# A change to a kernel

A Trainium2 kernel in raw Bass. Each change is traced through the code before it is run; then its result is given, and at the end why.

## The inputs

From the reference program:

~~~python
D_MODEL = 1024
BATCH = 1
SEQ = 256
DEPTH = 1
CHUNK = 64
EPS = 1e-6
RWKV_HEAD = 64
RWKV_HEADS = 8
RWKV_WIDTH = RWKV_HEADS * RWKV_HEAD
DECAY_LORA = 64
ICLR_LORA = 64
GATE_LORA = 128
GN_EPS = 64e-5
MLSTM_HEADS = 4
MLSTM_DK = 64
MLSTM_DV = 128
MLSTM_QK = MLSTM_HEADS * MLSTM_DK
MLSTM_WIDTH = MLSTM_HEADS * MLSTM_DV
CONV_WIDTH = 4
GATE_SOFTCAP = 15.0
MIX_WIDTH = RWKV_WIDTH + MLSTM_WIDTH
RWKV_COLS = 3 * RWKV_WIDTH + DECAY_LORA + ICLR_LORA + GATE_LORA
MLSTM_COLS = 2 * MLSTM_QK + 2 * MLSTM_WIDTH + 2 * MLSTM_HEADS
IN_COLS = RWKV_COLS + MLSTM_COLS
N_GROUPS = 4
EXPERTS_PER_GROUP = 8
N_EXPERTS = N_GROUPS * EXPERTS_PER_GROUP
TOP_K = 2
D_EXPERT = 256
DEPTH_2 = 2
N_EVEN = (DEPTH_2 + 1) // 2
N_ODD = DEPTH_2 // 2
GLA_HEADS = 4
GLA_DK = 64
GLA_DV = 128
GLA_RANK = 16
GLA_TAU = 16.0
GLA_CHUNK = 64
GLA_QK = GLA_HEADS * GLA_DK
GLA_V = GLA_HEADS * GLA_DV
SWA_HEADS = 8
SWA_KV_HEADS = 2
SWA_HEAD_DIM = 64
SWA_GROUP = SWA_HEADS // SWA_KV_HEADS
WINDOW = 128
def setup_inputs(seed=0):
    out = dict(first_inputs(seed))
    for name, value in second_inputs(seed + 1).items():
        if name != "x":
            out[name + "_2"] = value
    return out
def setup_inputs(seed=0):
    import zlib
    import numpy as np
    out = dict(_drawn_inputs(seed))
    spreads = {}
    factors = {'ada_b': 4.535,
     'mix_norm_w': 8.0,
     'rwkv_w_up': 25.304,
     'rwkv_k_k': 200.0,
     'rwkv_k_a': 4.478,
     'rwkv_gn_w': 64.0,
     'rwkv_gn_b': 200.0,
     'mlstm_conv_b': 200.0,
     'mlstm_i_b': 64.0,
     'mlstm_hn_w': 64.0,
     'ffn_norm_w': 34.528,
     'moe_b_group': 64.0,
     'moe_b_router': 64.0,
     'final_norm_w': 2.718,
     'gla_b_gate_2': 8.0,
     'gla_norm_w_2': 23.933,
     'attn_sinks_2': 200.0,
     'rwkv_w0': 8.0,
     'mlstm_conv_w': 8.0,
     'mlstm_f_b': 8.0,
     'ada_b_2': 2.956,
     'rel_bias_2': 20.594,
     'pool_scale_2': 5.947}
    for name, (base, spread) in spreads.items():
        noise = np.random.default_rng([zlib.crc32(name.encode()), seed]).standard_normal(out[name].shape)
        drawn = base * np.exp(spread * noise) if base else spread * noise
        out[name] = __import__('jax').numpy.asarray(drawn.astype(out[name].dtype))
    for name, factor in factors.items():
        out[name] = (out[name] * factor).astype(out[name].dtype)
    return out
~~~

## The kernel

This version passes the check below. Parts that the changes do not touch are left out, as marked.

~~~python
from contextlib import ExitStack
import concourse.bass as bass
from concourse import mybir
F32 = mybir.dt.float32
BF16 = mybir.dt.bfloat16
F32R = mybir.dt.float32r
I32 = mybir.dt.int32
ALU = mybir.AluOpType
ACT = mybir.ActivationFunctionType
AX_X = mybir.AxisListType.X
P = 128
D = 1024
SEQ = 256
# ... lines 14 to 24 left out
SLOT = 2048
RING = 8
CAP = 15.0
NG, EG = 4, 8
# ... lines 29 to 48 stand in the diff
    "z.rstd0": 1, "z.rstd1": 2, "c.sig": 1, "n.sq0": 1, "n.sq1": 2, "n.a": 6, "w.col7": 1, "w.col8": 2,
# ... lines 50 to 58 left out
    48, "m.s": 50, "w.shift": 23, "r.sq": 2, "w.mod": 27, "r.kmod": 6, "r.scan": 10, "r.pend": 13, "r.bh": 14,
# ... lines 60 to 66 stand in the diff
    "l0.vh": 6, "l0.v": 8, "l0.x0": 12, "pn.ss0": 1, "pn.xn0": 2, "l0.x1": 16, "pn.ss1": 3, "pn.xn1": 4,
    "pn.mod": 4, "pn.vh": 6, "pn.v": 8, "pp.h": 10, "pp.x0": 15, "l1.ss0": 1, "l1.xn0": 2, "pp.x1": 19,
    "l1.ss1": 3, "l1.xn1": 4, "l1.mod": 4, "l1.vh": 6, "l1.v": 8, "l1.x0": 12, "z.ss0": 1, "z.out0": 2,
    "l1.x1": 16, "z.ss1": 3, "z.out1": 4, "n.t": 4, "w.prm": 1, "w.if": 2, "m.bc": 1, "m.sc0": 2, "m.sc1": 3,
    "m.num": 4, "r.n2": 1, "r.wa": 2, "r.vt": 3, "r.bonus": 4, "r.bt": 5, "r.kt": 6, "o.t": 8, "q.t": 4,
    "e.lgt": 1, "e.rt": 2, "e.rank": 3, "bn.t": 4, "bg.lr": 1, "bg.z": 2, "bg.at0": 3, "bg.tr": 5, "bg.ds": 6, "bg.o": 7, "bs.s0": 1,
    "bs.pt0": 7, "bs.o": 13, "l0.t": 4, "pn.t": 4, "pp.mm": 4, "l1.t": 4,
}
class Counter:
    def __init__(self, eng, sem, n=0):
        self.eng, self.sem, self.n = eng, sem, n
    def link(self, ins):
        self.n += 1
        ins.then_inc(self.sem, 1)
        self.eng.wait_ge(self.sem, self.n)
    def mark(self, ins):
        self.n += 1
        ins.then_inc(self.sem, 1)
    def at(self, name):
        assert STEP[name] == self.n, (name, self.n)
def program(nc, A, out):
    ctx = ExitStack()
    with ctx:
        def sb(name, shape, dt=F32):
            return ctx.enter_context(nc.sbuf_tensor(name, shape, dt))
        def sem(name):
            return ctx.enter_context(nc.semaphore(name))
        ps = ctx.enter_context(nc.psum_tensor("ps", [P, 8, 512], F32))
# ... lines 95 to 103 left out
        ring, ring_lo = sb_twice("ring", [P, RING, SLOT])
        macc, macc_r = sb_twice("macc", [P, 3, D])
        gate1, gate1_r = sb_twice("gate1", [P, 2, D])
        KB = 256
        arena, arena_r = sb_twice("arena", [P, 91 * KB])
        def area(kb, words):
            return arena[:, int(kb * KB):int(kb * KB) + words]
# ... lines 111 to 132 left out
        grk = hT[:, :, :].rearrange("p k t -> p (k t)").rearrange("p (g h s) -> p g h s", g=4, h=4)
# ... lines 134 to 148 stand in the diff
        ccol = sb("ccol", [P, 16])
        csig = sb("csig", [P, 16])
        adab_c = sb("adab_c", [P, 6, 8])
        norm_c = sb("norm_c", [P, 2, 8])
# ... lines 153 to 163 stand in the diff
        mrow = arena[0:64, 14 * KB:20 * KB].rearrange("p (i t) -> p i t", i=6)
        sel4 = arena[0:4, 20 * KB:22 * KB].rearrange("p (h n) -> p h n", h=4)
        v = {s: sem("v_" + s) for s in "c n w m r i s p y o q e f bn bp bg bs bo l0 pn pp l1 z".split()}
        a = {s: sem("a_" + s) for s in "c n w m r i s o q e f bn bp bg bs bo l0 pn l1 z".split()}
        g = {s: sem("g_" + s) for s in "c n m r y q f bn bp bg l0 pn pp l1 z".split()}
        t = {s: sem("t_" + s) for s in "n w m r i o q e bn bg bs bo l0 pn pp l1".split()}
        ring_in = [sem(f"ring_in{i}") for i in range(RING)]
# ... lines 171 to 181 left out
        lw, cum, av, pcum, pinv, kn, kx, sq, kmod, bh, kh, bend, kend, rkp = (tmp(i) for i in range(14))
# ... lines 183 to 216 left out
        gate2 = area(20, 4 * D).rearrange("p (m n) -> p m n", m=4)
        mod2 = area(36, 4 * 32).rearrange("p (m n) -> p m n", m=4)
# ... lines 219 to 233 left out
        at = area(54, 1024).rearrange("p (a h t) -> p a h t", a=TT, h=4)
# ... lines 235 to 247 left out
        PAD = 16
        hp = area(0, 8 * 272).rearrange("p (k t) -> p k t", k=KT)
        hp_tok = hp[:, :, PAD:]
        pa = area(9, 8 * 272).rearrange("p (k t) -> p k t", k=KT)
# ... lines 252 to 258 stand in the diff
        frl = area(16, 1024).rearrange("p (a n) -> p a n", a=TT)
# ... lines 260 to 262 left out
        mlp_hi = [area_r(kb, SLOT) for kb in (0, 8, 40, 48, 56, 64, 72, 80)]
# ... lines 264 to 270 stand in the diff
        rt_in, par2_in, bias_out, bias_in, nrm_in, pool_in = (
            sem(n) for n in ("rt_in", "par2_in", "bias_out", "bias_in", "nrm_in", "pool_in"))
        t_gather, t_gu, t_turn, t_dn, t_scatter, t_fin, a_hg, a_silu, a_y, v_sel, v_act, v_hg, v_turn, v_ye, v_ada2, v_fin = (
            sem(n) for n in ("t_gather", "t_gu", "t_turn", "t_dn", "t_scatter", "t_fin", "a_hg", "a_silu", "a_y", "v_sel", "v_act",
                             "v_hg", "v_turn", "v_ye", "v_ada2", "v_fin"))
        ring2 = [sem(f"ring2_{i}") for i in range(RING)]
# ... lines 277 to 284 stand in the diff
        scratch_d = nc.dram_tensor("bias_rows", (SWA_H, P * 384), F32, kind="Internal").ap()
# ... lines 286 to 344 left out
        bs_bank = (2, 3, 4, 5, 7, 6)
# ... lines 346 to 350 left out
        stream = [("ada", n) for n in range(8)]
# ... lines 352 to 370 left out
        def a_norm(act, st, shift, scale, after=None, between=None, meanwhile=None, out=hT, hi=None):
# ... lines 372 to 410 left out
        def v_residual_norm(dve, c, st, gate, base, ready, nst, shift, scale, mod=None, out=hT):
            cn = Counter(dve, v[nst])
            for tt in range(TT):
                v_residual(dve, c, st, gate, base, tt, ready)
                v_mean(dve, cn, nst, tt)
                v_xn(dve, cn, nst, tt)
            v_norm_out(dve, cn, nst, shift, scale, mod, out)
        def v_norm(dve, st, shift, scale, mod=None, meanwhile=None):
# ... lines 419 to 426 left out
        def v_norm_out(dve, c, st, shift, scale, mod=None, out=hT):
            if mod:
                mod(c)
            c.at(st + ".mod")
            for k in (0, 1, 4, 5):
                dve.wait_ge(t[st], k // 2 + 1)
                c.link(nc.vector.tensor_scalar(out[:, k, :], ps[:, k // 2, 256 * (k % 2):256 * (k % 2) + 256],
                                               scale[:, k:k + 1], shift[:, k:k + 1], ALU.mult, ALU.add))
                if k == 1:
                    c.at(st + ".vh")
            c.at(st + ".v")
# ... lines 438 to 453 left out
        def trailing(eng, lo, x, hi):
            return eng.tensor_tensor(lo, x, hi.bitcast(F32), ALU.subtract)
        def t_norm(pe, st, tiles=False, after=None):
# ... lines 457 to 527 left out
        def sp_tail(sp):
# ... lines 529 to 541 left out
            sp.dma_start(nrm_b, A["final_norm_w"].rearrange("(o n) -> o n", o=1).to_broadcast([P, D])).then_inc(nrm_in, 16)
# ... lines 543 to 549 stand in the diff
# ... lines 550 to 563 left out
# ... lines 564 to 573 stand in the diff
                if i == RING:
                    sp.wait_ge(t_dn, 2 * NI)
# ... lines 576 to 591 left out
            sp.wait_ge(t_fd, 16)
            sp.dma_start(poolw[:, :, :, :], A["pool_w_2"][0].rearrange("g (r p) n -> p g r n", p=P)).then_inc(pool_in, 16)
            sp.dma_start(psc_b, A["pool_scale_2"].to_broadcast([P, D])).then_inc(pool_in, 16)
# ... lines 595 to 601 stand in the diff
                sp.dma_start(out[0, P * tt:P * tt + P, :], x_sb[:, tt, :]).then_inc(s_out, 16)
            sp.wait_ge(s_out, 32)
        def w1_in(sp, layer, m, j, r):
            s_ = 4 * (j % 2) + r
# ... lines 606 to 609 left out
        def w2_in(eng, layer, m, j, r):
            s_ = 4 * (j % 2) + 2 + r
# ... lines 612 to 627 left out
        def _(sp):
# ... lines 629 to 631 left out
            for i, (kind, n) in enumerate(stream):
                if i >= RING:
                    k0, n0 = stream[i - RING]
# ... lines 635 to 639 left out
                if kind == "ada":
                    vec, q = n // 4, n % 4
                    src = A["ada_w"][0].rearrange("(p t) n -> p t n", t=8)[:, 2 * q:2 * q + 2, vec * D:(vec + 1) * D]
                    sp.dma_start(dst.rearrange("p (t n) -> p t n", t=2), src).then_inc(ring_in[i % RING], 16)
                else:
                    src = A["w_in"][0].rearrange("(p t) n -> p t n", t=8)[:, :, 256 * n:256 * n + 256]
                    sp.dma_start(dst.rearrange("p (t n) -> p t n", t=8), src).then_inc(ring_in[i % RING], 16)
            sp.wait_ge(t_ada, 5)
# ... lines 648 to 667 stand in the diff
# ... lines 668 to 674 left out
# ... lines 675 to 681 stand in the diff
            k(nc.gpsimd.memset(w_if[:, :, :], 0.0))
# ... lines 683 to 774 left out
# ... lines 775 to 781 stand in the diff
# ... lines 782 to 788 left out
            cf, cn = Counter(pool, g["f"]), Counter(pool, g["bn"])
# ... lines 790 to 808 left out
            for q in range(3):
                pool.wait_ge(a["bs"], STEP[f"bs.hi{q}"])
                c.link(trailing(nc.gpsimd, ring_lo[:, (9 + q) % RING, :], ring[:, (9 + q) % RING, :], out_hi[q]))
# ... lines 812 to 825 stand in the diff
                c.link(nc.gpsimd.memset(buf[:, :, 0:PAD], 0.0))
            c.at("pp.zero")
            pool.wait_ge(v["pn"], STEP["pn.v"])
            pool.wait_ge(a["pn"], STEP["pn.a"])
            window_sum(c, nc.gpsimd, pa, hp, 0, 2, 1)
            pool.wait_ge(v["bo"], STEP["bo.len"])
# ... lines 832 to 834 left out
# ... lines 835 to 841 stand in the diff
        def a_mlp_loop(act, layer):
            def squares(m, j, tt, first=False):
                n = 16 * layer + 4 * m + 2 * j + tt + 1
                act.wait_ge(t_up, n)
# ... lines 846 to 868 left out
        def a_w1_hi(act, layer, m, j, parts=(0, 1)):
            for r in parts:
                s_ = 4 * (j % 2) + r
                act.wait_ge(mlp_in[s_], ring2_n[s_] + 64 * layer + 16 * (m + j // 2) + 16)
                nc.scalar.copy(mlp_hi[s_], ring[:, s_, :]).then_inc(a_w1, 1)
        def a_hT_hi(act, st, hi, half):
            act.wait_ge(v[st], STEP[st + (".vh", ".v")[half]])
            k = 4 * half
            nc.scalar.copy(hi[:, k:k + 4, :], hT[:, k:k + 4, :]).then_inc(a_hi, 1)
        def v_hT_lo(dve, st, hi, n):
# ... lines 879 to 888 stand in the diff
            if not (isinstance(m, int) and m == 0 and j == 0):
                dve.wait_ge(t_fd, n - 2)
            src = ps[:, 6 + tt, :].rearrange("p (f n) -> p f n", f=4)
            nc.vector.tensor_copy(fact_hi[:, tt], src).then_inc(v_fact_t, 1)
            dve.wait_ge(v_fact_t, 2 * n - 1)
            trailing(nc.vector, fact_lo[:, tt], src, fact_hi[:, tt]).then_inc(v_fact_t, 1)
        def v_w2_lo(dve, layer, m, j):
            for r in range(2):
                s_ = 4 * (j % 2) + 2 + r
# ... lines 898 to 925 stand in the diff
            with dve.Fori(0, 3) as m:
# ... lines 927 to 930 left out
# ... lines 931 to 937 stand in the diff
                s0 = 4 * (j % 2)
                if not first:
                    pe.wait_ge(a_fact, 32 * layer + 8 * m + 4 * j + 2 * tt - 2)
                for k in range(KT):
# ... lines 942 to 948 stand in the diff
                ins.then_inc(t_up, 1)
            def turn(m, j, tt, first=False):
                pe.wait_ge(a_fact, 32 * layer + 8 * m + 4 * j + 2 * tt + 2)
# ... lines 952 to 986 left out
# ... lines 987 to 994 stand in the diff
# ... lines 995 to 1200 left out
            act.wait_ge(t["bg"], STEP["bg.tr"])
# ... lines 1202 to 1207 stand in the diff
            def out_hi_copy(q):
                act.wait_ge(ring2[(9 + q) % RING], 32)
                c.link(nc.scalar.copy(out_hi[q], ring[:, (9 + q) % RING, :]))
                c.at(f"bs.hi{q}")
            def exp_part(part):
                act.wait_ge(v["bs"], STEP[f"bs.sub{part}"])
                s_ = sc[:, :, P * part:P + 2 * P * part]
# ... lines 1215 to 1253 left out
        def _(dve):
# ... lines 1255 to 1606 left out
            def gathered(p, part):
                dve.wait_ge(t_gather, 4 * p + 2 * part + 2)
                for i in range(2):
                    k = 4 * part + 2 + i
                    ins = nc.vector.tensor_scalar(hT[:, k, :], ps[:, 7, 256 * i:256 * i + 256], mod_c[:, 3, k:k + 1],
# ... lines 1612 to 1623 stand in the diff
                    if 2 * q + r == 0:
                        ins = nc.vector.tensor_scalar(acc, w, cc, None, ALU.mult)
                    else:
# ... lines 1627 to 1638 stand in the diff
                else:
                    nc.vector.tensor_copy(gate2[:, m, 512 * (part - 1):512 * part], ps[:, bank, :]).then_inc(v_fin, 1)
# ... lines 1641 to 1650 left out
            for part in range(2):
                gathered(0, part)
# ... lines 1653 to 1667 stand in the diff
# ... lines 1668 to 1672 left out
# ... lines 1673 to 1704 stand in the diff
                                                      ALU.mult, ALU.mult))
                c.at(f"f.n{tt}")
            cn = Counter(dve, v["bn"])
# ... lines 1708 to 1715 left out
            v_xn(dve, cn, "bn", 0)
# ... lines 1717 to 1730 stand in the diff
# ... lines 1731 to 1733 left out
# ... lines 1734 to 1745 stand in the diff
# ... lines 1746 to 1764 left out
            for tt in range(TT):
                ov = og[:, tt, :].rearrange("p (h n) -> p h n", h=4)
                c.link(nc.vector.tensor_tensor(ov, ov, small[:, 8 + 4 * tt:12 + 4 * tt].unsqueeze(2).to_broadcast([P, 4, P]), ALU.mult))
# ... lines 1768 to 1773 stand in the diff
            def under_maximum(o, s_, n):
# ... lines 1775 to 1812 left out
            c.at("bo.lo")
# ... lines 1814 to 1826 stand in the diff
# ... lines 1827 to 1834 left out
            dve.wait_ge(g["pp"], STEP["pp.g"])
# ... lines 1836 to 1852 stand in the diff
            dve.wait_ge(nrm_in, 32)
            for tt in range(TT):
                v_residual(dve, c, "l1", gate2[:, 3, :], 0, tt, lambda j: dve.wait_ge(t_fd, 31 + j // 2))
# ... lines 1856 to 1861 left out
        def _(pe):
# ... lines 1863 to 2151 left out
            def down(i):
# ... lines 2153 to 2159 left out
                for f in range(2):
                    moe_landed(pe, i, 4 + f)
                    for h in range(2):
                        for j in range(QE):
                            rows = slice(CAPQ * j, CAPQ * j + CAPQ)
                            ins = nc.tensor.matmul(ps[rows, 6 + h, :], tb[:, P * f + CAPQ * j:P * f + CAPQ * j + CAPQ],
                                                   down_w[:, f, j, 512 * h:512 * h + 512], start=f == 0, stop=f == 1,
                                                   skip_group_check=True)
                    ins.then_inc(t_dn, 1)
            def scatter(i):
                pe.wait_ge(a_y, i + 1)
                pe.wait_ge(v_ye, i + 1)
                for tt in range(TT):
                    for h in range(2):
                        ins = nc.tensor.matmul(ps[:, 2 * tt + h, :], tb[:, 256 + P * tt:256 + P * tt + P],
# ... lines 2175 to 2185 stand in the diff
                    ins = nc.tensor.matmul(ps[:, bank, :], ones[:, :], accs[2][:, 512 * (part - 1):512 * part],
                                           start=True, stop=True)
                ins.then_inc(t_fin, 1)
            maccs = [macc[:, vec, :] for vec in range(3)]
            for part in range(2):
                gather(0, part)
            for i in range(NI):
                m = MOD_DONE.get(i)
# ... lines 2194 to 2221 stand in the diff
            pe.wait_ge(a["bn"], STEP["bn.a"])
            pe.wait_ge(par2_in, 16 * 16)
            def projection(i):
# ... lines 2225 to 2229 left out
                bank = bin_bank(i)
# ... lines 2231 to 2253 left out
            c.mark(ins)
# ... lines 2255 to 2260 stand in the diff
                tok = slice(P * tt, P * tt + P)
# ... lines 2262 to 2271 left out
            c.at("bg.tr")
# ... lines 2273 to 2278 stand in the diff
                    ins = nc.tensor.matmul(ps[:, ds_bank[ch], 256 * i:256 * i + 256], ket[rows, tt, P * i:P * i + P],
# ... lines 2280 to 2285 left out
            for tt in range(TT):
                for i in range(2):
# ... lines 2288 to 2291 left out
                    for h in (2 * i, 2 * i + 1):
                        ins = nc.tensor.matmul(ps[:, tt, P * h:P * h + P], at[:, tt, h, :], vg[:, tt, P * h:P * h + P],
                                               start=False, stop=True, skip_group_check=True)
# ... lines 2295 to 2306 stand in the diff
                                           start=True, stop=True)
# ... lines 2308 to 2338 left out
            for j in range(4):
                for k in range(KT):
                    if j == 0 and k % 2 == 0:
                        pe.wait_ge(v["bo"], k // 2 + 1)
                    cols = slice(D * (k % 2) + 512 * (j % 2), D * (k % 2) + 512 * (j % 2) + 512)
# ... lines 2344 to 2346 left out
# ... lines 2347 to 2358 stand in the diff
# ... lines 2359 to 2393 left out
    arrays, A = {}, {}
# ... lines 2395 to 2397 left out
        A[name] = nc.dram_tensor(f"in_{name}_dram", a.shape, _mybir.dt.from_np(a.dtype), kind="ExternalInput").ap()
# ... lines 2399 to 2402 left out
~~~

## The check

Each version is built for the chip and then run in the instruction-level simulator with its race detector on. The run must end, and the outputs must be finite and agree with the reference within bounds. A version can fail by a data race, a semaphore race, a deadlock, NaN or inf, wrong values, a read of memory that it has not written, or a refusal by the build. The simulator fills memory that was never written with NaN and refuses most reads of bytes that still belong to an earlier tile.

## Change 1, to the kernel above

~~~diff
--- before.py
+++ after.py
@@ -29,20 +29,21 @@
 QE = 4
 QUADS = NE // QE
 CAPQ = P // QE
-ITEMS = [("main", 0), ("main", 1), ("over", 0), ("main", 2), ("main", 3), ("over", 1),
-         ("main", 4), ("main", 5), ("over", 2), ("main", 6), ("main", 7), ("over", 3)]
+ITEMS = [("main", 0), ("over", 0), ("main", 1), ("main", 2), ("over", 1), ("main", 3), ("main", 4), ("over", 2),
+         ("main", 5), ("main", 6), ("over", 3), ("main", 7)]
 NI = len(ITEMS)
-N_MODS = [0, 3, 6, 3, 3, 6, 3, 3, 6, 3, 0, 0]
+N_MODS = [0, 4, 0, 0, 4, 0, 0, 4, 0, 0, 0, 0]
 MOD0 = [sum(N_MODS[:i]) for i in range(NI + 1)]
-MOD_DONE = {MOD0.index(12 * (m + 1)): m for m in range(3)}
-N_PIECES = 48
+MOD_DONE = {MOD0.index(12): 0}
+ADA0, ADA1, ADA2 = 24, 48, 144
+N_PIECES = 96
 FF_SLOTS = 4
 GLA_H, GLA_DV = 4, 128
 SWA_H = 8
 N_BUCKETS, MAX_DIST, WINDOW = 32, 128, 128
 BIG = -1e30
 STEP = {
-    "c.ident": 8, "c.zeros": 17, "n.rstd0": 1, "n.rstd1": 2, "c.masks": 40, "m.rs": 1, "r.zero": 5, "r.rkp":
+    "c.ident": 7, "c.zeros": 16, "n.rstd0": 1, "n.rstd1": 2, "c.masks": 39, "m.rs": 1, "r.zero": 5, "r.rkp":
     7, "r.kh": 8, "r.kend": 9, "y.rs0": 1, "y.rs1": 2, "y.free": 4, "y.const": 15, "q.rstd0": 1, "q.rstd1": 2, "f.rstd0": 1,
     "bn.rstd0": 1, "f.rstd1": 2, "bn.rstd1": 2, "bp.zero": 3, "bp.len": 9, "bg.rs": 1, "bg.lo": 4, "l0.rstd0":
     1, "l0.rstd1": 2, "pn.rstd0": 1, "pn.rstd1": 2, "pp.zero": 3, "pp.g": 8, "l1.rstd0": 1, "l1.rstd1": 2,
@@ -60,7 +61,7 @@
     "r.bend": 15, "r.q": 18, "r.bon": 19, "i.done": 56, "y.sub0": 3, "y.var0": 6, "y.done0": 9, "y.sub1": 12,
     "y.var1": 15, "y.done1": 18, "o.gate": 1, "o.x0": 5, "q.ss0": 1, "q.xn0": 2, "o.x1": 9, "q.ss1": 3,
     "q.xn1": 4, "q.mod": 4, "q.vh": 6, "q.v": 8, "e.lgt": 1, "e.g": 4, "e.d": 22, "e.cw": 31, "e.mk": 32, "e.pick": 52, "e.rk": 57, "f.mod": 2, "f.x0": 6,
-    "f.ss0": 7, "f.n0": 8, "f.x1": 12, "bn.ss0": 1, "f.ss1": 13, "bn.xn0": 2, "f.n1": 14, "f.own1": 18, "bn.ss1": 3,
+    "f.ss0": 7, "f.n0": 8, "f.x1": 12, "bn.ss0": 1, "f.ss1": 13, "bn.xn0": 2, "f.n1": 14, "f.own1": 16, "f.own2": 18, "bn.ss1": 3,
     "bn.xn1": 4, "bn.mod": 4, "bn.vh": 6, "bn.v": 8, "bg.scan": 4, "bg.kt": 6, "bg.kend": 8, "bg.at": 10,
     "bg.state": 22, "bg.ss": 26, "bg.y": 31, "bs.sub0": 6, "bs.sub1": 14, "bs.den": 18, "bs.y": 21, "bo.lo":
     4, "bo.len": 5, "bo.x0": 9, "l0.ss0": 1, "l0.xn0": 2, "bo.x1": 13, "l0.ss1": 3, "l0.xn1": 4, "l0.mod": 4,
@@ -134,15 +135,16 @@
         dtmp = sb("dtmp", [P, 512])
         ident = sb("ident", [P, P])
         ones = sb("ones", [P, P])
-        headblk = sb("headblk", [P, P])
         headsel = sb("headsel", [P, 2])
-        masks = sb("masks", [P, 7, P])
+        masks = sb("masks", [P, 8, P])
+        headblk = masks[:, 7, :]
+        early = sb("early", [P, D])
         same16, same32, same64 = masks[:, 0, :], masks[:, 1, :], masks[:, 2, :]
         m_n16t, m_n16 = masks[:, 3, :], masks[:, 0, :]
         m_32, m_64 = masks[:, 1, :], masks[:, 4, :]
         m_ak, m_rb, m_causal = masks[:, 5, :], masks[:, 2, :], masks[:, 6, :]
-        reset = sb("reset", [P, SEQ])
-        prm = sb("prm", [P, P])
+        reset = early[:, 0:256]
+        prm = early[:, 256:384]
         prm_c = sb("prm_c", [P, 80])
         mu_c, w0_c, a0_c, kk_c = prm_c[:, 0:14], prm_c[:, 14:18], prm_c[:, 18:22], prm_c[:, 22:26]
         ka_c, rk_c, cb_c, cw_c = prm_c[:, 26:30], prm_c[:, 30:34], prm_c[:, 34:38], prm_c[:, 38:54]
@@ -153,11 +155,11 @@
         mod_c = sb("mod_c", [P, 4, 8])
         small = sb("small", [P, 64])
         nhalf = sb("nhalf", [P, 16])
-        pick = sb("pick", [P, 52])
-        pick_i = sb("pick_i", [P, 32], I32)
+        pick = early[:, 672:724]
+        pick_i = early[:, 724:756].bitcast(I32)
         wup = sb("wup", [P, 2, 512])
         gup = area(47, 512)
-        w_if = sb("w_if", [P, 8, 36])
+        w_if = early[:, 384:672].rearrange("p (t n) -> p t n", t=8)
         rowp = macc[:, 0:2, :].rearrange("p v n -> p (v n)")[:, 0:1536].rearrange("p (i n) -> p i n", i=3)
         gate_b = sb("gate_b", [36, 2])
         bon = sb("bon", [P, TT, 8])
@@ -252,7 +254,10 @@
         pb_ = area(40, 6 * 272).rearrange("p (k t) -> p k t", k=6)
         short = area(36.5, 64).rearrange("p (g t) -> p g t", g=4)
         pcnt, pcnti = area(56, 16), area(56.5, 16).bitcast(mybir.dt.int32)
-        mod3_acc = [wup[:, :, :].rearrange("p j n -> p (j n)"), gate2[:, 0, :], gate2[:, 3, :]]
+        mod3_acc = [[wup[:, :, :].rearrange("p j n -> p (j n)"), gate2[:, 0, :], gate2[:, 2, :]],
+                    [masks[:, :, :].rearrange("p i n -> p (i n)"), early[:, :], gate2[:, 3, :]]]
+        mod1_slot = [macc[:, 0, :], macc[:, 1, :], gate1[:, 0, :], gate1[:, 1, :]]
+        mod1_acc = [macc[:, 2, :], wup[:, :, :].rearrange("p j n -> p (j n)"), area(8, D)]
         mod3_slot = [dtmp[:, :], area(88, 512)]
         poolw = area(64, 2048).rearrange("p (g r n) -> p g r n", g=4, r=2)
         psc_b = area(72, 1024)
@@ -264,7 +269,6 @@
         gT_hi = gate1_r[:, :, :].rearrange("p v n -> p (v n)").rearrange("p (k t) -> p k t", k=KT)
         nrm_b = wup[:, :, :].rearrange("p j n -> p (j n)")
         zeros_b = sb("zeros_b", [P, P], BF16)[:, :]
-        ring_zero = sb("ring_zero", [P, 512], BF16)[:, :]
         moe_in = ring_in[0:6]
         over_in = [sem(f"over_in{i}") for i in range(3)]
         ada2_in = [sem(f"ada2_in{i}") for i in range(2)]
@@ -277,8 +281,8 @@
         t_bin, t_bout, hot_in = (sem(n) for n in ("t_bin", "t_bout", "hot_in"))
         mlp_in = ring2
         ring2_n = [16 * len(range(i, 13, RING)) for i in range(RING)]
-        t_up, t_ft, t_fd, a_fact, v_fact_t, a_w1, g_w1, v_w1, a_w2, v_w2 = (
-            sem(n) for n in ("t_up", "t_ft", "t_fd", "a_fact", "v_fact_t", "a_w1", "g_w1", "v_w1", "a_w2", "v_w2"))
+        t_up, t_ft, t_fd, a_fact, v_fact_t, a_w1, v_w1, a_w2, v_w2 = (
+            sem(n) for n in ("t_up", "t_ft", "t_fd", "a_fact", "v_fact_t", "a_w1", "v_w1", "a_w2", "v_w2"))
         t_bias, a_bias, a_hi, v_lo = (
             sem(n) for n in ("t_bias", "a_bias", "a_hi", "v_lo"))
         mod3_in = [sem(f"mod3_in{i}") for i in range(2)]
@@ -543,7 +547,7 @@
             sp.wait_ge(g["y"], STEP["y.const"])
             for m in range(4):
                 bias = A["ada_b_2"][m // 2, m % 2:m % 2 + 1, 2 * D:3 * D]
-                if m < 3:
+                if m < 2:
                     sp.dma_start(gate2[:, m, :], bias.to_broadcast([P, D])).then_inc(par2_in, 16)
                 else:
                     sp.dma_start(gate2[0:1, m, :], bias).then_inc(par2_in, 16)
@@ -564,10 +568,31 @@
             for c in (0, 1):
                 main_in(sp, 0, c)
             sp_moe(sp)
+            mod1_in(sp, 0)
+            mod1_in(sp, 1)
             sp_block2(sp)
+        mod1_done = [ada2_in[0], ada2_in[1], ring_in[6], ring_in[7]]
+        mod1_base = [96, 96] + [16 * len(range(s_, len(stream), RING)) for s_ in (6, 7)]
+        def mod1_piece(n):
+            return (2, 0, 1)[n // 8], n % 8
+        def mod1_in(sp, n):
+            vec, k = mod1_piece(n)
+            if n < 2:
+                sp.wait_ge(t_fin, 3)
+            elif n == 2:
+                sp.wait_ge(t_scatter, NI)
+            elif n == 3:
+                sp.wait_ge(v["f"], STEP["f.x1"])
+            else:
+                sp.wait_ge(v_ada2, ADA0 + n - 3)
+            sp.dma_start(mod1_slot[n % 4], A["ada_w_2"][0, 1].rearrange("(p t) n -> p t n", t=8)
+                         [:, k, vec * D:(vec + 1) * D]).then_inc(mod1_done[n % 4], 16)
         def sp_block2(sp):
             for i, (kind, c0) in enumerate(stream2):
                 if i >= RING:
+                    first = 2 if i == RING else 4 * (i - RING) + 4
+                    for n in range(first, min(4 * (i - RING) + 8, 24)):
+                        mod1_in(sp, n)
                     sp.wait_ge(t_bin, i - RING + 1)
                 elif i % 4 == 0:
                     sp.wait_ge(t_gu, 2 * NI - 1 + i // 4)
@@ -595,7 +620,7 @@
             first_chunks_in(sp, 1, (0, 1, 2, 3, 4, 5, 6, 7))
             sp_mlp(sp, 1)
             sp.wait_ge(v["pp"], STEP["pp.x1"])
-            sp.wait_ge(t_fin, 3 * 3 + 1)
+            sp.wait_ge(t_fin, 7)
             sp.dma_start(gate2[:, 0, :], A["final_norm_w_2"].rearrange("(o n) -> o n", o=1).to_broadcast([P, D])).then_inc(nrm_in, 16)
             for tt in range(TT):
                 sp.wait_ge(v["z"], STEP[f"z.out{tt}"])
@@ -648,20 +673,13 @@
             for i, name in enumerate(("rwkv_gn_w", "rwkv_gn_b", "mlstm_hn_w")):
                 sp.dma_start(rowp[:, i, :], A[name].to_broadcast([P, 512])).then_inc(row_in, 16)
             sp_tail(sp)
-        def g_w1_lo(pool, layer, m, j):
-            pool.wait_ge(a_w1, 16 * layer + 4 * m + 2 * j + 1)
-            trailing(nc.gpsimd, ring_lo[:, 4 * j, :], ring[:, 4 * j, :], mlp_hi[4 * j]).then_inc(g_w1, 1)
-        def g_mlp_loop(pool, layer):
-            with pool.Fori(0, 4) as m:
-                for j in range(2):
-                    g_w1_lo(pool, layer, m, j)
         def piece(n):
-            return n // 16, n // 2 % 8, n % 2
+            return n // 48, n // 16 % 3, n // 2 % 8, n % 2
         def mod3_piece(pool, n):
-            vec, k, h = piece(n)
+            m, vec, k, h = piece(n)
             if n >= 2:
-                pool.wait_ge(v_ada2, 24 * 3 + n - 1)
-            pool.dma_start(mod3_slot[n % 2], A["ada_w_2"][1, 1].rearrange("(p t) n -> p t n", t=8)
+                pool.wait_ge(v_ada2, ADA1 + n - 1)
+            pool.dma_start(mod3_slot[n % 2], A["ada_w_2"][1, m].rearrange("(p t) n -> p t n", t=8)
                            [:, k, vec * D + 512 * h:vec * D + 512 * h + 512]).then_inc(mod3_in[n % 2], 16)
         @block.gpsimd
         def _(pool):
@@ -675,7 +693,6 @@
             k(nc.gpsimd.memset(prm[:, :], 0.0))
             k(nc.gpsimd.memset(rel_sb[:, :], BIG))
             k(nc.gpsimd.memset(zeros_b[:, :], 0.0))
-            k(nc.gpsimd.memset(ring_zero[:, :], 0.0))
             c.at("c.ident")
             k(nc.gpsimd.memset(raw[:, :, :, 0:1], 0.0))
             k(nc.gpsimd.memset(convraw[:, :, 0:3], 0.0))
@@ -775,7 +792,7 @@
             c.link(nc.gpsimd.iota(ki[:, 211:212], pattern=[[0, 1]], base=0, channel_multiplier=2))
             c.link(nc.gpsimd.tensor_copy(iota, ki[:, 0:P]))
             c.link(nc.gpsimd.tensor_copy(kf, ki[:, 128:212]))
-            c.link(nc.gpsimd.memset(gate2[:, 3, :], 0.0))
+            c.link(nc.gpsimd.memset(gate2[:, 2:4, :], 0.0))
             c.link(nc.gpsimd.memset(lg_t, 0.0))
             c.link(nc.gpsimd.tensor_tensor(r_sel, ident[:, 0:36], ident[:, 64:100], ALU.add))
             c.at("y.const")
@@ -812,14 +829,8 @@
             c.at("bg.lo")
             g_norm(pool, "l0")
             pool.wait_ge(v["bo"], STEP["bo.x1"])
-            mod3_piece(pool, 0)
-            mod3_piece(pool, 1)
-            g_w1_lo(pool, 0, 0, 0)
-            for ch in range(8):
-                if ch < 7:
-                    g_w1_lo(pool, 0, (ch + 1) // 2, (ch + 1) % 2)
-                for n in range(6 * ch + 2, min(6 * ch + 8, N_PIECES)):
-                    mod3_piece(pool, n)
+            for n in range(N_PIECES):
+                mod3_piece(pool, n)
             g_norm(pool, "pn")
             c = Counter(pool, g["pp"])
             for buf in (hp, pa, pb_):
@@ -835,7 +846,6 @@
             lengthen(c, nc.gpsimd, 1, pb_)
             c.at("pp.g")
             g_norm(pool, "l1")
-            g_mlp_loop(pool, 1)
             g_norm(pool, "z")
         mod_of = [(mod2[:, 0, 0:8], mod2[:, 0, 8:16]), (mod2[:, 1, 0:8], mod2[:, 1, 8:16]),
                   (mod2[:, 2, 16:24], mod2[:, 2, 24:32]), (mod2[:, 3, 0:8], mod2[:, 3, 8:16])]
@@ -879,10 +889,11 @@
             for i, k in enumerate((0, 4)):
                 dve.wait_ge(a_hi, 2 * n + i + 1)
                 trailing(nc.vector, hT_lo[:, k:k + 4, :], hT[:, k:k + 4, :], hi[:, k:k + 4, :]).then_inc(v_lo, 1)
-        def v_w1_lo(dve, layer, m, j):
-            s_ = 4 * (j % 2) + 1
-            dve.wait_ge(a_w1, 16 * layer + 4 * m + 2 * j + 2)
-            trailing(nc.vector, ring_lo[:, s_, :], ring[:, s_, :], mlp_hi[s_]).then_inc(v_w1, 1)
+        def v_w1_lo(dve, layer, m, j, parts=(0, 1)):
+            for r in parts:
+                s_ = 4 * (j % 2) + r
+                dve.wait_ge(a_w1, 16 * layer + 4 * m + 2 * j + r + 1)
+                trailing(nc.vector, ring_lo[:, s_, :], ring[:, s_, :], mlp_hi[s_]).then_inc(v_w1, 1)
         def v_squares_t(dve, layer, m, j, tt):
             n = 16 * layer + 4 * m + 2 * j + tt + 1
             dve.wait_ge(t_ft, n)
@@ -898,28 +909,40 @@
                 dve.wait_ge(a_w2, 16 * layer + 4 * m + 2 * j + r + 1)
                 trailing(nc.vector, ring_lo[:, s_, :], ring[:, s_, :], mlp_hi[s_]).then_inc(v_w2, 1)
         def mod3_step(dve, n):
-            vec, k, h = piece(n)
-            acc = mod3_acc[vec][:, 512 * h:512 * h + 512]
+            m, vec, k, h = piece(n)
+            acc = mod3_acc[m][vec][:, 512 * h:512 * h + 512]
             dve.wait_ge(mod3_in[n % 2], 16 * (n // 2 + 1))
             if n > 1:
-                dve.wait_ge(v_ada2, 24 * 3 + n - 1)
+                dve.wait_ge(v_ada2, ADA1 + n - 1)
             if k == 0 and vec < 2:
                 ins = nc.vector.tensor_scalar(acc, mod3_slot[n % 2], ccol[:, 8 + k:9 + k], None, ALU.mult)
             else:
                 ins = nc.vector.scalar_tensor_tensor(acc, mod3_slot[n % 2], ccol[:, 8 + k:9 + k], acc, ALU.mult, ALU.add)
             ins.then_inc(v_ada2, 1)
+        def mod1_step(dve, n):
+            vec, k = mod1_piece(n)
+            acc, s_ = mod1_acc[vec], n % 4
+            dve.wait_ge(mod1_done[s_], mod1_base[s_] + 16 * (n // 4 + 1))
+            if k == 0:
+                ins = nc.vector.tensor_scalar(acc, mod1_slot[s_], ccol[:, 8:9], None, ALU.mult)
+            else:
+                dve.wait_ge(v_ada2, ADA0 + n)
+                ins = nc.vector.scalar_tensor_tensor(acc, mod1_slot[s_], ccol[:, 8 + k:9 + k], acc, ALU.mult, ALU.add)
+            ins.then_inc(v_ada2, 1)
         def v_chunk(dve, layer, m, j, first=False, last=False, pieces=()):
             if not last:
-                v_w1_lo(dve, layer, m, j + 1)
+                v_w1_lo(dve, layer, m, j + 1, (0,))
             if not first:
                 v_squares_t(dve, layer, m, j - 1, 1)
-            for n in pieces[0:2]:
+            if not last:
+                v_w1_lo(dve, layer, m, j + 1, (1,))
+            for n in pieces[0:4]:
                 mod3_step(dve, n)
             v_w2_lo(dve, layer, m, j)
-            for n in pieces[2:4]:
+            for n in pieces[4:8]:
                 mod3_step(dve, n)
             v_squares_t(dve, layer, m, j, 0)
-            for n in pieces[4:6]:
+            for n in pieces[8:12]:
                 mod3_step(dve, n)
         def v_mlp_loop(dve, layer):
             v_chunk(dve, layer, 0, 0, first=True)
@@ -931,7 +954,7 @@
         def v_mlp_mod3(dve):
             for ch in range(8):
                 m, j = (0, 0) if ch == 0 else ((ch - 1) // 2, (ch - 1) % 2 + 1)
-                v_chunk(dve, 0, m, j, first=ch == 0, last=ch == 7, pieces=range(6 * ch, 6 * ch + 6))
+                v_chunk(dve, 0, m, j, first=ch == 0, last=ch == 7, pieces=range(12 * ch, 12 * ch + 12))
             v_squares_t(dve, 0, 3, 1, 1)
         def t_mlp_loop(pe, layer):
             def up(m, j, tt, first=False):
@@ -942,7 +965,7 @@
                     if first and tt == 0 and k % 4 == 0:
                         pe.wait_ge(v_lo, 2 * layer + 1 + k // 4)
                     if tt == 0 and k % 4 == 0:
-                        pe.wait_ge((g_w1, v_w1)[k // 4], 8 * layer + 2 * m + j + 1)
+                        pe.wait_ge(v_w1, 16 * layer + 4 * m + 2 * j + k // 4 + 1)
                     tok, cols = slice(P * tt, P * tt + P), slice(512 * (k % 4), 512 * (k % 4) + 512)
                     ins = mm3(ps[:, 4 + tt, :], gT_hi[:, k, tok], hT_lo[:, k, tok], mlp_hi[s0 + k // 4][:, cols],
                               ring_lo[:, s0 + k // 4, cols], start=k == 0, stop=k == KT - 1)
@@ -987,8 +1010,9 @@
             down(3, 1, 1)
         def t_zero(pe):
             for j in range(4):
-                ins = nc.tensor.matmul(ps[:, j, :], zeros_b[:, 0:P], ring_zero, start=True, stop=True,
-                                       skip_group_check=True)
+                for q in range(4):
+                    ins = nc.tensor.matmul(ps[:, j, P * q:P * q + P], zeros_b, zeros_b, start=True, stop=True,
+                                           skip_group_check=True)
             return ins
         @block.scalar
         def _(act):
@@ -1202,6 +1226,8 @@
             c.link(nc.scalar.copy(ket[:, :, :], ps[:, 0, :].rearrange("p (a n) -> p a n", a=2)))
             c.at("bg.ket")
             for i in range(4, 9):
+                if i == 6:
+                    act.wait_ge(t_fin, 5)
                 copied(i)
             cp.at("bp.a")
             c = Counter(act, a["bs"])
@@ -1612,12 +1638,9 @@
                                                   mod_c[:, 2, k:k + 1], ALU.mult, ALU.add)
                 ins.then_inc(v_hg, 1)
             def modulation(n):
-                m, k = n // 12, n % 12
-                vec, q = k // 4, k % 4
+                vec, q = n // 4, n % 4
                 acc = macc[:, vec, :]
                 dve.wait_ge(ada2_in[n % 2], 16 * (n // 2 + 1))
-                if m and q == 0:
-                    dve.wait_ge(t_fin, 3 * (m - 1) + (1, 1, 3)[vec])
                 for r in range(2):
                     w = ada2_slot[n % 2][:, D * r:D * r + D]
                     cc = ccol[:, 8 + 2 * q + r:9 + 2 * q + r]
@@ -1627,12 +1650,12 @@
                         ins = nc.vector.scalar_tensor_tensor(acc, w, cc, acc, ALU.mult, ALU.add)
                     ins.then_inc(v_ada2, 1)
                     dve.wait_ge(v_ada2, 2 * n + r + 1)
-            def finished(m, part, bank):
-                dve.wait_ge(t_fin, 3 * m + part + 1)
+            def finished(nth, m, part, bank):
+                dve.wait_ge(t_fin, nth)
                 if part == 0:
                     o = mod2[:, m, 16:32] if m == 2 else mod2[:, m, 0:16]
                     nc.vector.tensor_copy(o, ps[:, bank, 0:16]).then_inc(v_fin, 1)
-                elif m < 3:
+                elif m < 2:
                     dve.wait_ge(par2_in, 16 * 16)
                     gv = gate2[:, m, 512 * (part - 1):512 * part]
                     nc.vector.tensor_tensor(gv, gv, ps[:, bank, :], ALU.add).then_inc(v_fin, 1)
@@ -1653,15 +1676,14 @@
             for i in range(NI):
                 m = MOD_DONE.get(i)
                 mods = list(range(MOD0[i], MOD0[i + 1]))
-                early = 2 if ITEMS[i][0] == "over" else 0
                 if m is not None:
-                    finished(m, 0, 5)
-                for n in mods[:early]:
+                    finished(1, 0, 0, 5)
+                for n in mods[0:2]:
                     modulation(n)
                 if i < NI - 2:
                     selection(i + 2)
                 if m is not None:
-                    finished(m, 1, 5)
+                    finished(2, 0, 1, 5)
                 dve.wait_ge(a_silu, i + 1)
                 if i:
                     dve.wait_ge(t_turn, i)
@@ -1673,32 +1695,32 @@
                 nc.vector.tensor_copy(tb, ps[:, 5, :]).then_inc(v_turn, 1)
                 if turned_in:
                     gathered(i // 2 + 1, 1)
-                for n in mods[early:2 * early]:
+                for n in mods[2:4]:
                     modulation(n)
                 dve.wait_ge(t_dn, 2 * i + 2)
                 if i:
                     dve.wait_ge(t_scatter, i)
                 nc.vector.tensor_copy(y_e[:, 512:1024], ps[:, 7, :]).then_inc(v_ye, 1)
                 if m is not None:
-                    finished(m, 2, 5)
-                for n in mods[2 * early:]:
-                    modulation(n)
+                    finished(3, 0, 2, 5)
             c = Counter(dve, v["f"])
             def mod_own(c, m):
                 c.link(nc.vector.tensor_tensor(mod2[:, m, 0:16], mod2[:, m, 0:16],
                                                adab2_c[:, 2 * m:2 * m + 2, :].rearrange("p v t -> p (v t)"), ALU.add))
                 c.link(nc.vector.scalar_tensor_tensor(mod2[:, m, 8:16], mod2[:, m, 8:16], 1.0, norm2_c[:, m, :],
                                                       ALU.add, ALU.mult))
-            dve.wait_ge(v_fin, 9)
+            dve.wait_ge(v_fin, 3)
             dve.wait_ge(par2_in, 16 * 16)
             mod_own(c, 0)
             c.at("f.mod")
-            def mods_last(_):
-                mod_own(c, 1)
-                c.link(nc.vector.tensor_tensor(mod2[:, 2, 16:32], mod2[:, 2, 16:32], prm_c[:, 64:80], ALU.add))
-                c.link(nc.vector.scalar_tensor_tensor(mod2[:, 2, 24:32], mod2[:, 2, 24:32], 1.0, prm_c[:, 56:64],
-                                                      ALU.add, ALU.mult))
-                c.at("f.own1")
+            def mods_of_pool(_):
+                finished(7, 2, 0, 4)
+                dve.wait_ge(v_fin, 7)
+                cf = Counter(dve, v["f"], STEP["f.own1"])
+                cf.link(nc.vector.tensor_tensor(mod2[:, 2, 16:32], mod2[:, 2, 16:32], prm_c[:, 64:80], ALU.add))
+                cf.link(nc.vector.scalar_tensor_tensor(mod2[:, 2, 24:32], mod2[:, 2, 24:32], 1.0, prm_c[:, 56:64],
+                                                       ALU.add, ALU.mult))
+                cf.at("f.own2")
             def final(tt):
                 dve.wait_ge(g["f"], STEP[f"f.rstd{tt}"])
                 c.link(nc.vector.scalar_tensor_tensor(x_sb[:, tt, :], x_sb[:, tt, :], small[:, tt:tt + 1], nrm_b,
@@ -1717,14 +1739,18 @@
             final(1)
             v_mean(dve, cn, "bn", 1)
             v_xn(dve, cn, "bn", 1)
-            v_norm_out(dve, cn, "bn", *mod_of[0], mod=mods_last)
+            v_norm_out(dve, cn, "bn", *mod_of[0])
             c = Counter(dve, v["bg"])
+            for n in range(0, 8):
+                mod1_step(dve, n)
             dve.wait_ge(a["bg"], STEP["bg.ln"])
             c.link(nc.vector.tensor_scalar(zb[:, :, :], zb[:, :, :], -1.0, 0.0, ALU.mult, ALU.max))
             c.link(nc.vector.tensor_tensor(zb[:, :, :], zb[:, :, :], az[:, :, :], ALU.add))
             for i in range(2):
                 c.link(nc.vector.tensor_tensor_scan(nb2[:, i, :], reset[:, :], zb[:, i, :], 0.0, ALU.mult, ALU.add))
             c.at("bg.scan")
+            for n in range(8, 11):
+                mod1_step(dve, n)
             dve.wait_ge(a["bg"], STEP["bg.exp"])
             dve.wait_ge(a["bp"], 2)
             c.link(nc.vector.scalar_tensor_tensor(qg[:, :, :], qg[:, :, :], 0.125, eb[:, :, :], ALU.mult, ALU.mult))
@@ -1734,12 +1760,18 @@
             c.link(nc.vector.tensor_tensor(chunk2(kend2), chunk2(kg), gdec[:, :, :].unsqueeze(3).to_broadcast([P, 2, NC, CH]),
                                            ALU.mult))
             c.at("bg.kend")
+            for n in range(11, 17):
+                mod1_step(dve, n)
+            for part in (1, 2):
+                finished(3 + part, 1, part, 3 + part)
             dve.wait_ge(g["bp"], STEP["bp.len"])
             for tt in range(TT):
                 dve.wait_ge(t["bg"], STEP["bg.at0"] + tt)
                 c.link(nc.vector.tensor_tensor(at[:, tt], ps[:, 2 + tt, :].rearrange("p (h t) -> p h t", h=4),
                                                m_rb.unsqueeze(1).to_broadcast([P, 4, P]), ALU.mult))
             c.at("bg.at")
+            for n in range(17, 24):
+                mod1_step(dve, n)
             dve.wait_ge(t["bg"], STEP["bg.ds"])
             dve.wait_ge(g["bp"], STEP["bp.zero"])
             for ch in range(NC - 1):
@@ -1768,6 +1800,11 @@
                 c.link(nc.vector.tensor_tensor(ov, ov, ggn.unsqueeze(1).to_broadcast([P, 4, P]), ALU.mult))
             c.link(nc.vector.tensor_tensor(og, og, ggs[:, :, :], ALU.mult))
             c.at("bg.y")
+            finished(6, 1, 0, 5)
+            dve.wait_ge(v_fin, 6)
+            cf = Counter(dve, v["f"], STEP["f.n1"])
+            mod_own(cf, 1)
+            cf.at("f.own1")
             c = Counter(dve, v["bs"])
             mx, es, dn = swm[:, 0:16], swm[:, 16:32], swm[:, 32:48]
             parts = ((0, sc[:, :, 0:P], P), (8, sc[:, :, P:3 * P], 2 * P))
@@ -1814,13 +1851,16 @@
             dve.wait_ge(g["bp"], STEP["bp.len"])
             c.link(nc.vector.reciprocal(short[:, :, :], short[:, :, :]))
             c.at("bo.len")
-            v_residual_norm(dve, c, "bo", gate2[:, 0, :], 4, lambda j: dve.wait_ge(t_bout, j + 1), "l0", *mod_of[1])
+            v_residual_norm(dve, c, "bo", gate2[:, 0, :], 4, lambda j: dve.wait_ge(t_bout, j + 1), "l0", *mod_of[1],
+                            mod=lambda _: v_w1_lo(dve, 0, 0, 0, (0,)))
             v_hT_lo(dve, "l0", gT_hi, 0)
-            v_w1_lo(dve, 0, 0, 0)
+            v_w1_lo(dve, 0, 0, 0, (1,))
             v_mlp_mod3(dve)
             c = Counter(dve, v["l0"], STEP["l0.v"])
             v_residual_norm(dve, c, "l0", gate2[:, 1, :], 0, lambda j: dve.wait_ge(t_fd, 15 + j // 2), "pn", *mod_of[2],
-                            out=hp_tok)
+                            mod=mods_of_pool, out=hp_tok)
+            finished(8, 2, 1, 6)
+            finished(9, 2, 2, 7)
             c = Counter(dve, v["pp"])
             dve.wait_ge(a["pn"], STEP["pn.a"])
             dve.wait_ge(g["pp"], STEP["pp.zero"])
@@ -1836,17 +1876,18 @@
             mean_less_input(c, 0, pa)
             mean_less_input(c, 1, pb_)
             c.at("pp.h")
-            finished(3, 0, 0)
-            finished(3, 1, 1)
-            finished(3, 2, 2)
+            finished(10, 3, 0, 0)
+            finished(11, 3, 1, 1)
+            finished(12, 3, 2, 2)
             dve.wait_ge(v_fin, 12)
-            cf = Counter(dve, v["f"], STEP["f.own1"])
+            cf = Counter(dve, v["f"], STEP["f.own2"])
             mod_own(cf, 3)
             dve.wait_ge(pool_in, 32)
             c.link(nc.vector.tensor_tensor(gate2[:, 2, :], gate2[:, 2, :], psc_b, ALU.mult))
-            v_residual_norm(dve, c, "pp", gate2[:, 2, :], 4, lambda j: dve.wait_ge(t["pp"], j + 1), "l1", *mod_of[3])
+            v_residual_norm(dve, c, "pp", gate2[:, 2, :], 4, lambda j: dve.wait_ge(t["pp"], j + 1), "l1", *mod_of[3],
+                            mod=lambda _: v_w1_lo(dve, 1, 0, 0, (0,)))
             v_hT_lo(dve, "l1", gT_hi, 1)
-            v_w1_lo(dve, 1, 0, 0)
+            v_w1_lo(dve, 1, 0, 0, (1,))
             v_mlp_loop(dve, 1)
             c = Counter(dve, v["l1"], STEP["l1.v"])
             cz = Counter(dve, v["z"])
@@ -2175,11 +2216,11 @@
                                                y_e[:, 512 * h:512 * h + 512], start=i == 0, stop=i == NI - 1,
                                                skip_group_check=True)
                 ins.then_inc(t_scatter, 1)
-            def finish(m, part, bank, accs):
+            def finish(part, bank, accs, tiles=False):
                 if part == 0:
                     for vec in range(2):
                         for k in range(KT):
-                            cols = slice(P * k, P * k + P) if m == 2 else slice(k, None, 8)
+                            cols = slice(P * k, P * k + P) if tiles else slice(k, None, 8)
                             ins = nc.tensor.matmul(ps[:, bank, 8 * vec + k:8 * vec + k + 1], accs[vec][:, cols], ones[:, 0:1],
                                                    start=True, stop=True)
                 else:
@@ -2194,28 +2235,28 @@
                 gate_up(i, 0)
                 if m is not None:
                     pe.wait_ge(v_turn, i)
-                    pe.wait_ge(v_ada2, 24 * (m + 1))
-                    finish(m, 0, 5, maccs)
+                    pe.wait_ge(v_ada2, ADA0)
+                    finish(0, 5, maccs)
                 gate_up(i, 1)
                 if m is not None:
-                    pe.wait_ge(v_fin, 3 * m + 1)
-                    finish(m, 1, 5, maccs)
+                    pe.wait_ge(v_fin, 1)
+                    finish(1, 5, maccs)
                 if i:
                     scatter(i - 1)
                 both_next = i % 2 and i < NI - 1
                 if both_next:
                     gather(i // 2 + 1, 0)
                 if m is not None:
-                    pe.wait_ge(v_fin, 3 * m + 2)
+                    pe.wait_ge(v_fin, 2)
                 elif i - 1 in MOD_DONE:
-                    pe.wait_ge(v_fin, 3 * MOD_DONE[i - 1] + 3)
+                    pe.wait_ge(v_fin, 3)
                 turn(i)
                 if both_next:
                     gather(i // 2 + 1, 1)
                 down(i)
                 if m is not None:
                     pe.wait_ge(v_turn, i + 1)
-                    finish(m, 2, 5, maccs)
+                    finish(2, 5, maccs)
             scatter(NI - 1)
             t_norm(pe, "bn", after="f")
             pe.wait_ge(v["bn"], STEP["bn.v"])
@@ -2255,6 +2296,9 @@
             c.at("bg.z")
             projection(1)
             projection(2)
+            pe.wait_ge(v_ada2, ADA0 + 8)
+            for part in (1, 2):
+                finish(part, 3 + part, mod1_acc)
             projection(3)
             pe.wait_ge(a["bg"], STEP["bg.pad"])
             for tt in range(TT):
@@ -2273,6 +2317,7 @@
             projection(4)
             pe.wait_ge(a["bg"], STEP["bg.ket"])
             pe.wait_ge(v["bg"], STEP["bg.at"])
+            pe.wait_ge(v_fin, 5)
             for ch in range(NC - 1):
                 rows, tt = slice(CH * (ch % 2), CH * (ch % 2) + CH), ch // 2
                 for i in range(2):
@@ -2295,12 +2340,16 @@
             c.mark(ins)
             c.at("bg.o")
             projection(7)
+            pe.wait_ge(v_ada2, ADA1)
+            finish(0, 5, mod1_acc)
             projection(8)
             c = Counter(pe, t["bs"])
             pe.wait_ge(a["bp"], STEP["bp.a"])
             for j in range(6):
                 hs = range(4 * j, 4 * j + 4) if j < 2 else range(2 * (j - 2), 2 * (j - 2) + 2)
                 n = P if j < 2 else 2 * P
+                if bs_bank[j] == 5:
+                    pe.wait_ge(v_fin, 6)
                 for i, h in enumerate(hs):
                     q = slice(0, P) if j < 2 else slice(P, 2 * P)
                     ins = nc.tensor.matmul(ps[:, bs_bank[j], n * i:n * i + n], sq_t[:, h // 2, q], kz[:, h // 4, h % 2, 0:n],
@@ -2347,12 +2396,16 @@
                 ins.then_inc(t_bout, 1)
             t_norm(pe, "l0")
             t_mlp_loop(pe, 0)
+            pe.wait_ge(v_ada2, ADA1 + 48)
+            for part, bank in enumerate((4, 6, 7)):
+                finish(part, bank, mod3_acc[0], tiles=True)
             t_norm(pe, "pn", tiles=True, after="l0")
             pe.wait_ge(a["pn"], STEP["pn.a"])
             pe.wait_ge(v["pn"], STEP["pn.v"])
-            pe.wait_ge(v_ada2, 24 * 3 + N_PIECES)
+            pe.wait_ge(v_ada2, ADA2)
             for part in range(3):
-                finish(3, part, part, mod3_acc)
+                finish(part, part, mod3_acc[1])
+            pe.wait_ge(v_fin, 9)
             c = Counter(pe, t["pp"])
             pe.wait_ge(g["pp"], STEP["pp.g"])
             pe.wait_ge(v["pp"], STEP["pp.h"])
~~~

### Trace

**Step 1. Hunks in order.**
- ITEMS, N_MODS, MOD_DONE: overflow items now sit between mains, with 12 modulation pieces in the expert phase instead of 36. ADA0/1/2 = 24/48/144; 96 pool pieces.
- STEP: c.* down by one; f.own1 16; f.own2 18.
- Buffers: `headblk` becomes `masks[:, 7]`; reset, prm, w_if, pick and pick_i live in `early`; `ring_zero` goes. `mod3_acc` is doubled; `mod1_slot` and `mod1_acc` are new.
- `g_w1` is dropped; `v_w1` counts both halves.
- SP: `mod1_in`, and a new t_fin threshold. Pool: 96 pieces, memset of gate2[2:4], no w1 low halves.
- DVE: `mod1_step`, `mods_of_pool`, renumbered `finished` calls, a `mod=` hook for l0, pn and l1.
- PE: `t_zero` split, finishes into banks 5; 4, 5; 5; 4, 6, 7; 0, 1, 2. ACT: one t_fin wait.

**Step 2. Space and views.** Removed bytes per partition: headblk 512, reset 1024, prm 512, pick 208, pick_i 128, w_if 1152, ring_zero 1024, in total 4560. Added: masks 512, early 4096, in total 4608. Growth is 48 bytes. The slices 0:256, 256:384, 384:672, 672:724, 724:756 are disjoint. The DVE local `early` that would have shadowed the tensor is removed.

**Step 3. Expert modulation counts.** MOD0 is 0,0,4,4,4,8,8,8,12, so index(12) = 8. Items 1, 4 and 7 each run `mods[0:2]` and `mods[2:4]`; 12 pieces of two increments give v_ada2 = 24 = ADA0. At i = 8 the finishes raise t_fin to 1, 2, 3; at i = 9 PE takes the `elif` and waits v_fin 3. Each of the two ada2_in semaphores reaches 6·16 = 96, matching `mod1_base`. Item-dependent weight loading is left out.

**Step 4. Can SP and DVE block each other in mod1?** Load n waits v_ada2 ≥ 24+n−3, which is step n−4 done, the right slot reuse. At i = 8 SP issues n = 2..7; n = 7 needs step 3. DVE runs steps 0..7 before waiting bg.ln. At i = 9, n = 11 needs step 7. At i = 10, n = 15 needs step 11, which follows bg.kend and needs only early projections. At i = 11, n = 19 needs step 15, and DVE runs 11..16 there. At i = 12, n = 23 needs step 19, in the group 17..23. PE's `ADA0 + 8` needs only steps 0..7. No cycle appears in these lines.

**Step 5. mod1 storage.** macc[0] and macc[1] are loaded after t_fin 3, after their last matmul reads. gate1[1] is reloaded after f.x1. wup is also `nrm_b`, but step 16 follows both `final` calls on DVE, each linked. area(8) is read by the finishes ending at t_fin 5; ACT waits that before copied(6). Other users of area(8) are left out.

**Step 6. PSUM and v_fin.** finished(4,…,4) and (5,…,5) match `finish(part, 3 + part)`. PE waits v_fin 5 before bg.ds and v_fin 6 before bs on bank 5. Banks 4, 6, 7 then carry m = 2, and v_fin 9 precedes pp. Bank 4's last up result was consumed before the last turn via a_fact. The `bin_bank` assignments are left out.

**Step 7. t_zero.** Each of four 128-column matmuls with start clears the whole bank's bits, leaving only columns 384..511 set. The Trainium skill's PSUM page says a later matmul without start overwrites where the bit is clear and adds where it is set. The data are zero, so both give the same sum.

**Step 8. v_w1.** Per chunk DVE emits r = 0 then r = 1; PE waits `16*layer+4*m+2*j+k//4+1`. For m = 0, j = 0 that is 1 and 2; for m = 3, j = 1 it is 15 and 16; layer 1 continues at 17. Counts match. In l0 and l1 DVE now waits for a_w1 before producing `.vh`; ACT's order there is left out, and `a_w1_hi` already has a `parts` argument.

**Step 9. mod3.** Load n waits 48+n−1, step n−2 done. DVE accumulates on n−2, the same half of the previous k. n = 0..47 use wup, gate2[0], gate2[2]; n = 48..95 use masks, early, gate2[3]. Printed reads of masks and reset lie earlier. gate2[2] and gate2[3] are zeroed by pool with the bias in row 0, so vec 2 always accumulates. finished(8) overwrites the first half of gate2[2] after t_fin 8 while PE reads the second half. gate2[0] is reloaded only after t_fin 7, past its read in part 0.

**Step 10. Who publishes the pool-layer scales to ACT?** Formerly `mods_last` wrote mod2[:, 2, 16:32] inside the bn norm, long before pn. Now `mods_of_pool` runs as the `mod=` hook of the pn norm. In `v_norm_out`, `mod(c)` runs first, then `c.at(st + ".mod")`, with "pn.mod": 4. "pn.xn1" is also 4. The hook ignores its argument and increments v_fin and `cf` on v["f"], so v["pn"] has reached 4 before mod2[:, 2] is copied, biased and scaled.

DVE writes only k = 0, 1, 4, 5 from banks 0 and 2. The other halves belong to ACT's `a_norm(act, st, shift, scale, ...)`, which takes shift and scale too, from the same entry of `mod_of`.

Could t["pn"] order it? PE issues the three finishes and then `t_norm(pe, "pn", ...)`. Its printed waits here are v_ada2 96 and, after the norm, v["pn"]; v_fin 9 comes later still. Transposes need only xn, available when v["pn"] = 4. So t["pn"] can rise while DVE is still in finished(7) or the two linked operations.

Could f.own2 order it? The name occurs only in `cf.at` and as a Counter start; no ACT hunk waits on it. A wait on f.own1 means 16, reached in the bg/bs phase, before this write. v["pn"] at 4 does not cover it either; only 5 or more would.

**Step 11. The same question for the other layers.** mod_own(cf, 1) is linked before bs, far ahead of l0. mod_own(cf, 3) is linked before the pp residual and so before l1.xn. Of l0, pn and l1, only pn has its scale written after the last xn increment. The body of `a_norm` is left out, so a wait on pn.vh there cannot be excluded; the `.mod` step points to a wait at 4.

**Step 12. Forecast.** Counting, slot reuse and bank order hold in the printed lines. The weak place is DVE's write of mod2[:, 2, 16:32] in `mods_of_pool` against ACT's shift and scale reads in the pn norm. Nothing printed orders them, because the hook signals v["f"] rather than v["pn"]. The engines synchronise only through semaphores, so the likely result is a race report on mod2. Residual doubt rests on ACT's unprinted waits.

Verdict before the run: it fails with a data race (chance of passing: 36 in 100).

### Result

The version failed with a data race.

~~~text
RaceCondition: Single-core race (core 0)
READ(arena) without proper synchronization with prior op WRITE(arena) which is DVE instruction #763, but this READ is only synchronized with DVE instructions through #761.
Prior Instruction I-4114 : DVE TensorTensor wait:S[v_fin]>=7 out=[dt.float32@arena_set+9296:[[23296, 128], [1, 16]]] in=[dt.float32@arena_set+9296:[[23296, 128], [1, 16]], dt.float32@prm_c_set+64:[[80, 128], [1, 16]]] op=AluOpType.add  update:S[v_f]++1
Current Instruction I-1996 : ACT Activation wait:S[t_pn]>=2 out=[dt.float32@arena_set+560:[[23296, 128], [1, 256]]] in=[dt.float32@ps_set+512:[[4096, 128], [1, 256]], dt.float32@arena_set+9298:[[23296, 128], [1, 1]], dt.float32@arena_set+9306:[[23296, 128], [1, 1]], 0] func=ActivationFunctionType.Identity  update:S[a_pn]++1
~~~

## Trying a fix

Step 10 found this. DVE #763 is the add on `mod2[:, 2, 16:32]` in `mods_of_pool`; I-1996 is ACT's pn output, reading shift and scale at 9298 and 9306, ordered only through #761. PE must wait for `f.own2` before the transposes, so that `t_pn` carries it.

~~~diff
--- before.py
+++ after.py
@@ -2400,4 +2400,5 @@
             for part, bank in enumerate((4, 6, 7)):
                 finish(part, bank, mod3_acc[0], tiles=True)
+            pe.wait_ge(v["f"], STEP["f.own2"])
             t_norm(pe, "pn", tiles=True, after="l0")
             pe.wait_ge(a["pn"], STEP["pn.a"])
~~~

Every pn transpose now follows count 18 on `v_f`, so ACT's wait on `t_pn` covers the copy, the add and the scale. DVE reaches the hook without a pn transpose, and `t_fin` 7 comes from finishes that PE issues earlier, so no cycle appears. Later increments of `v_f` follow the counted ones on DVE. The remaining risk is a fault hidden in the pool layer or the second MLP, whose ACT lines are left out. Chance of passing: 77 in 100.

The patched version passed the check.

The pass confirms that the new PE wait orders ACT's shift and scale reads; it was not run on a chip. The patch cures the fault with more order than needed: the pn transposes read none of `mod2`, yet they give up their overlap with `finished(7)` and the two linked operations. "PE must wait" is too strict: a wait for `f.own2` on ACT before its first read of `mod2[:, 2]` would order the same reads; that form was not run. That DVE needs no pn transpose to reach the hook rested partly on left-out bodies; the run ended without a deadlock.

## Why change 1 failed

The deciding rule is in the message and the Trainium skill's architecture page: engines are ordered only by semaphores, and a count reached before a write does not cover it. In the kernel before change 1, `mods_last` did the bias add and the scaling inside the bn norm, far ahead of pn. On a chip ACT could take unfinished shift and scale (not run).

The trace in hindsight. The forecast before the run was right. Step 10 decided it, by showing why neither t["pn"] nor v["pn"] at 4 orders the writes. Step 10 has one false phrase: "The name occurs only in `cf.at` and as a Counter start"; f.own2 also stands in STEP as 18, which changes nothing in the finding. Its list of PE's printed waits is also incomplete: a["pn"] and `ADA2` follow the norm too, and neither orders the earlier transposes. In step 1, "c.* down by one" holds for c.ident, c.zeros and c.masks; c.sig stays 1.

The result settles step 11's open doubt: no wait on pn.vh protected the reported ACT read. Steps 3, 5, 6, 8 and 11 left some lines unread as left out. The patched version adds one wait, keeps the counts and slots of steps 3 to 9, and showed no second fault in the check.

To carry over. When a write that another engine reads moves later, check that a semaphore step raised once the write is done reaches the reader, directly or through waits of other engines; a step reached before the write does not cover it.
